# A change to a kernel

A Trainium2 kernel in raw Bass. Each change is traced through the code before it is run; then its result is given, and at the end why.

## The inputs

From the reference program:

~~~python
D_MODEL = 1024
BATCH = 1
SEQ = 512
DEPTH = 1
ATTN_WIDTH = D_MODEL // 2
ATTN_HEAD_DIM = 64
ATTN_QK_DIM = ATTN_HEAD_DIM // 2
ATTN_HEADS = ATTN_WIDTH // ATTN_HEAD_DIM
POOL_WIDTH = D_MODEL // 4
POOL_WINDOWS = (2, 4, 8, 16)
POOL_GROUPS = len(POOL_WINDOWS)
POOL_GROUP_DIM = POOL_WIDTH // POOL_GROUPS
CONV_WIDTH = D_MODEL // 4
CONV_GROUPS = 4
CONV_K = 3
MIX_WIDTH = ATTN_WIDTH + POOL_WIDTH + CONV_WIDTH
IN_WIDTH = 3 * ATTN_WIDTH + POOL_WIDTH + 3 * CONV_WIDTH
D_FF = ((8 * D_MODEL // 3 + 255) // 256) * 256
Q_BLOCK = 128
EPS = 1e-6
N_MEM = 256
BLOCK = 128
FOX_HEADS = 8
FOX_HD = 64
SWA_HEADS = 8
SWA_KV_HEADS = 2
SWA_HD = 64
WINDOW = 128
MEM_HEADS = 4
MEM_HD = 128
N_BRANCH = 3
PEER_HEADS = 8
N_KEYS = 128
N_EXPERTS = N_KEYS * N_KEYS
PEER_QD = 256
PEER_TOPK = 16
PEER_CHUNK = 128
NEG_INF = -1e30
FOX_W = FOX_HEADS * FOX_HD
SWA_W = SWA_HEADS * SWA_HD
SWA_KV_W = SWA_KV_HEADS * SWA_HD
MEM_W = MEM_HEADS * MEM_HD
_drawn_inputs = setup_inputs
def setup_inputs(seed=0):
    out = dict(first_inputs(seed))
    for name, value in second_inputs(seed + 1).items():
        if name != "x":
            out[name + "_2"] = value
    return out
def setup_inputs(seed=0):
    import zlib
    import numpy as np
    out = dict(_drawn_inputs(seed))
    spreads = {}
    factors = {'lambda_q1': 8.0,
     'lambda_k1': 8.0,
     'lambda_q2': 5.238,
     'lambda_k2': 8.0,
     'norm1_g_2': 5.862,
     'b_gate_2': 8.0,
     'fox_q_g_2': 8.0,
     'fox_k_g_2': 8.0,
     'swa_q_g_2': 8.0,
     'swa_k_g_2': 8.0,
     'swa_sinks_2': 37.2,
     'mem_norm_g_2': 8.0,
     'mem_q_g_2': 8.0,
     'mem_k_g_2': 8.0,
     'norm2_g_2': 40.035}
    for name, (base, spread) in spreads.items():
        noise = np.random.default_rng([zlib.crc32(name.encode()), seed]).standard_normal(out[name].shape)
        drawn = base * np.exp(spread * noise) if base else spread * noise
        out[name] = jnp.asarray(drawn.astype(out[name].dtype))
    for name, factor in factors.items():
        out[name] = (out[name] * factor).astype(out[name].dtype)
    return out
~~~

## The kernel

This version passes the check below. Parts that the changes do not touch are left out, as marked.

~~~python
from contextlib import ExitStack
import concourse.bass as bass
from concourse import mybir
P = 128
T = 512
QT = T // P
D = 1024
KD = D // P
DFF = 2816
FT = DFF // P
FFN_GROUPS = (8, 8, 6)
HEADS = 8
# ... lines 13 to 15 left out
KEYS = 128
TOPK = 16
# ... lines 18 to 20 left out
SLAB = 2048
PARTS = 4
PART = SLAB // PARTS
N_ADA = 6 * D // 256
ADA_FIRST = 8
ADA_LATER_AT = 10
N_MID = 93
# ... lines 28 to 37 stand in the diff
I32 = mybir.dt.int32
ALU = mybir.AluOpType
ACT = mybir.ActivationFunctionType
AX = mybir.AxisListType.X
# ... lines 42 to 50 left out
TABLES = [("ident", 128), ("mean_all", 128), ("mean_64", 128), ("mean_128", 128), ("distance", 896),
          ("pool_recip", 1024), ("causal", 128), ("upto", 512), ("swa_distance", 256), ("swa_mask", 256), ("iota", 128),
          ("iota16", 16)]
TABLE_AT = {}
N_TABLE = 0
# ... lines 56 to 62 stand in the diff
        self.count = {}
# ... lines 64 to 72 stand in the diff
        def sem(name):
            return ctx.enter_context(nc.semaphore(name))
        X = sb("X", [P, KD, T])
        A_hi = sb("A_hi", [P, KD, T], F32R)
        A_lo = sb("A_lo", [P, KD, T], F32R)
        with nc.sbuf_tensor("B_plain", [P, KD, T], F32) as B_plain:
            pass
        B_hi = sb("B_hi", [P, KD, T], F32R)
        with nc.sbuf_tensor("B_lo_plain", [P, KD, T], F32) as B_lo_plain:
            pass
        B_lo = sb("B_lo", [P, KD, T], F32R)
        raw = sb("raw", [P, 2, SLAB])
        with nc.sbuf_tensor("W_plain", [P, 4, SLAB], F32) as W_plain:
            pass
# ... lines 87 to 92 stand in the diff
        mod = sb("mod", [P, 48])
        gs = sb("gs", [P, 2, KD])
        small = sb("small", [P, 56])
# ... lines 96 to 102 stand in the diff
                size *= n
            v = arena[:, start:start + size]
            if len(shape) == 2:
                v = v.rearrange("p (a b) -> p a b", b=shape[1])
            if len(shape) == 3:
                v = v.rearrange("p (a b c) -> p a b c", b=shape[1], c=shape[2])
            return v
        ident, mean_all, mean_64, mean_128 = (tab[:, i * P:(i + 1) * P] for i in range(4))
# ... lines 111 to 124 left out
        upto = at(16384, 512)
# ... lines 126 to 139 left out
        rest_a = at(7168, 2, KEYS)
        cand = at(7424, 2, 256)
        cand_rest = at(7936, 256)
        iota16 = at(8192, TOPK)
# ... lines 144 to 167 stand in the diff
        lin_ready = [sem(f"lin_ready{i}") for i in range(4)]
        lin_free = [sem(f"lin_free{i}") for i in range(4)]
        work_ready = [sem(f"work_ready{i}") for i in range(2)]
# ... lines 171 to 191 left out
        hot_ready, hot_used = sem("hot_ready"), sem("hot_used")
        g_copied, g_stored = sem("g_copied"), [sem("g_stored0"), sem("g_stored1")]
        pair_loaded = [sem("pair_loaded0"), sem("pair_loaded1")]
        gelu_stored = [sem("gelu_stored0"), sem("gelu_stored1")]
# ... lines 196 to 201 stand in the diff
            "ffn": (X, T, lambda k: gs[:, 1, k:k + 1], lambda k: mod[:, 24 + k:25 + k], "A"),
            "final": (X, T, lambda k: c_("g_final", k), None, None),
            "second": (X, T, lambda k: c_("g_norm1", k), None, "A"),
            "mem": (mem_t, MEM, lambda k: c_("g_mem", k), None, "B"),
# ... lines 206 to 253 left out
        def _(sp):
            base = N_ADA + N_MID + PAIRS
            sp.dma_start(c_row, cols_in[:, N_COLS:N_COLS + D]).then_inc(c_loaded, 16)
            for s in range(2):
                sp.dma_start(raw[:, s, :], stream[s, :, :]).then_inc(slab_loaded[s], 16)
            sp.dma_start(X[:, :, :], x_in.rearrange("(k p) t -> p k t", p=P)).then_inc(const_loaded, 16)
            for s in range(4):
                sp.dma_start(W_plain[:, s, :], stream[2 + s, :, :]).then_inc(ada_loaded[s], 16)
            def load_slab(n, place):
                sp.dma_start(raw[:, place, :], stream[n, :, :]).then_inc(slab_loaded[place], 16)
            for s in range(6, ADA_FIRST + 2):
                sp.wait_ge(ada_used, s - 5 if s < ADA_FIRST else s - 1)
                load_slab(s, s % 2)
            for s in range(2, ADA_LATER_AT):
                sp.wait_ge(slab_split, s - 1)
                load_slab(ADA_FIRST + s, s % 2)
            for s in range(ADA_FIRST, N_ADA + 2):
                if s < ADA_FIRST + 2:
                    sp.wait_ge(slab_split, ADA_LATER_AT - 1 + s - ADA_FIRST)
                else:
                    sp.wait_ge(ada_used, s - 1)
                load_slab(ADA_LATER_AT + s, s % 2)
            tail = (base - N_ADA) % 2
            with sp.Fori(N_ADA + ADA_LATER_AT + 2, base - tail - 1, 2) as s:
                for j in range(2):
                    sp.wait_ge(slab_split, s + (j - 1 - N_ADA))
                    sp.dma_start(raw[:, j, :], stream[s + j, :, :]).then_inc(slab_loaded[j], 16)
            for s in range(base - tail, base):
                sp.wait_ge(slab_split, s - 1 - N_ADA)
                sp.dma_start(raw[:, s % 2, :], stream[s, :, :]).then_inc(slab_loaded[s % 2], 16)
            def value_slab(s, j):
                slot = (base + j) % 2
                sp.wait_ge(slab_split, s + (j + base - N_ADA - 1))
                sp.dma_start(raw[:, slot, :], stream[s + (base + j), :, :]).then_inc(slab_loaded[slot], 16)
            def pair(s, j):
                if isinstance(s, int):
                    sp.wait_ge(g_stored[j], 8 * GB)
                    sp.wait_ge(g_stored[1 - j], 8 * GB)
# ... lines 292 to 298 stand in the diff
            for j in range(2):
                value_slab(0, j)
            for j in range(2):
                pair(0, j)
            with sp.Fori(2, PAIRS - 1, 2) as s:
# ... lines 304 to 322 stand in the diff
                    pool.wait_ge(slab_used, s + (j - 1))
                def high(part):
                    cols = slice(PART * part, PART * part + PART)
                    pool.tensor_copy(W_hi[:, j, cols], raw[:, j, cols]).then_inc(slab_half, 1)
                def low(part):
                    cols = slice(PART * part, PART * part + PART)
                    pool.wait_ge(slab_half, s * PARTS + (PARTS * j + part + 1))
# ... lines 330 to 336 left out
                low(PARTS - 1).then_inc(slab_split, 1)
            pool.memset(zero[:, :], 0.0).then_inc(zero_ready, 1)
# ... lines 339 to 344 left out
            for s in range(ADA_FIRST, N_ADA):
                pool.wait_ge(slab_loaded[s % 2], 8 * (s - s % 2 + ADA_LATER_AT - 4) + 16)
                w = ada_rows(raw[:, s % 2, :])
                pool.tensor_tensor(w, w, c_rows, ALU.mult).then_inc(ada_times_c, 1)
# ... lines 349 to 359 stand in the diff
            at_ = {"slab": 0, "lin": 0, "work": 0, "turn": 0, "values": 0}
            ready_in = [0, 0, 0, 0]
            mm = pe.matmul
# ... lines 363 to 375 left out
            def slab_done(last):
                tile_signal.append((slab_used, at_["slab"]))
                last.then_inc(slab_used, 1)
# ... lines 379 to 390 left out
            def slab():
                s = at_["slab"]
                at_["slab"] += 1
                pe.wait_ge(slab_split, s + 1)
# ... lines 395 to 402 left out
            def w_tile(slot, a, n=P):
                return W_hi[:, slot, a:a + n], W_lo[:, slot, a:a + n]
            def act_tile(which, k, a=0, n=T):
                hi, lo = (A_hi, A_lo) if which == "A" else (B_hi, B_lo)
                return hi[:, k, a:a + n], lo[:, k, a:a + n]
            def features_on_partitions(which, n_slabs, kts=KD, n=T, beside=iter(())):
                for _ in range(n_slabs):
                    slot = slab()
# ... lines 411 to 416 left out
            def behind_split(which, ks=range(KD), waits=range(KD), n_slabs=1, stride=256):
                slots = [slab() for _ in range(n_slabs)]
                per_slab = stride // P
                banks = [lin() for _ in range(n_slabs * per_slab)]
                for k in ks:
                    if k in waits:
                        take(lo_ready)
                    for i, b in enumerate(banks):
                        lh, ll = w_tile(slots[i // per_slab], stride * k + P * (i % per_slab))
                        rh, rl = act_tile(which, k)
# ... lines 427 to 433 left out
                                tile_signal.append((slab_used, at_["slab"] - n_slabs + 1 + i // per_slab))
                                last.then_inc(slab_used, 1)
            def tokens_on_partitions(which, n_slabs, blocks, first=0, width=256, beside=iter(())):
                for _ in range(n_slabs):
                    if width == 256:
                        slot = slab()
                    else:
                        slot = (N_ADA + at_["slab"] - 1) % 2
# ... lines 442 to 467 left out
            def attention(kind):
# ... lines 469 to 486 left out
                            queries, keys_ = act_tile("B", h // 2, P * q, P), act_tile("A", h // 2)
# ... lines 488 to 504 left out
                def values(u):
# ... lines 506 to 521 left out
                    for i in range(2 * per_head * q, 2 * per_head * (q + 1)):
# ... lines 523 to 527 left out
                        to = bank[gate["bank"]][:, :]
                        (lh, ll), (rh, rl) = w_tile(gate["slot"], 256 * k + P * (m % 2)), act_tile("A", k)
# ... lines 530 to 585 left out
            for br in BRANCHES:
# ... lines 587 to 592 left out
                        lin_done(product(bank[b][:, 0:HEADS], [(act_tile("A", k, P * q, P),
                                                                (wf_hi[:, k, :], wf_lo[:, k, :]))
                                                               for k in range(KD)]), b)
                    stage()
                elif br == "swa":
                    slot = slab()
                    b = lin()
                    lin_done(product(bank[b][:, :], [(w_tile(slot, 256 * k), act_tile("A", k))
                                                     for k in range(KD)]), b)
# ... lines 602 to 616 left out
                slot = slab()
                for m in range(4):
                    b = lin()
                    last = product(bank[b][:, :], [(w_tile(slot, 512 * k + P * m), act_tile("B", k))
                                                   for k in range(4)])
# ... lines 622 to 633 left out
            def u_half(s, odd, j, before=N_MID, token=None):
                slot = (N_ADA + before + odd + (s if isinstance(s, int) else 0)) % 2
# ... lines 636 to 646 stand in the diff
                        token(k)
            def u_slabs(first, n):
                for s in range(first, first + n):
                    for j in range(2):
                        u_half(s, 0, j)
            for h in range(HEADS):
# ... lines 653 to 657 left out
                for q in range(QT):
# ... lines 659 to 664 left out
                    if q in (1, 2):
                        u_half(h, 0, q - 1, before=at_["slab"] - h)
# ... lines 667 to 711 stand in the diff
            outputs_of(PAIRS - 2, 1, final=True)
        @block.scalar
        def _(act):
# ... lines 715 to 717 left out
            def step(ins):
                own[0] += 1
                ins.then_inc(act_step, 1)
                act.wait_ge(act_step, own[0])
            def stage_end():
                act.drain().then_inc(act_stage, 1)
                take(dve_stage)
            def load(to, name):
                a, b = TABLE_AT[name]
                act.dma_start(to, tables_in[:, a:b]).then_inc(table_loaded, 16)
# ... lines 728 to 759 left out
            def norm(name):
                src, n, _, shift, to = NORMS[name]
# ... lines 762 to 792 left out
            def attention(kind):
# ... lines 794 to 800 left out
                for u in range(len(us) + 3):
                    if u < len(us):
                        h, q = us[u]
                        w = P * (a["k1"](q) - a["k0"](q))
                        for p in range(a["parts"]):
# ... lines 806 to 814 left out
                            act.activation(p_place(kind, u, p, turn0)[:, 0:w], L_SLOTS[kind][i % places][:, 0:w],
                                           ACT.Exp, scale=-1.0, bias=small[:, 24 + i % places:25 + i % places],
                                           accum_out=small[:, 28 + i % 4:29 + i % 4]).then_inc(exp_ready, 1)
# ... lines 818 to 987 left out
            act.drain().then_inc(act_stage, 1)
            take(dve_stage)
            act.dma_start(keys.rearrange("p i k -> p (i k)"), keys_in).then_inc(table_loaded, 16)
# ... lines 991 to 994 left out
            act.drain().then_inc(act_stage, 1)
            def gelus(s, odd=0, tokens=None):
                p = (s + odd) % 2 if isinstance(s, int) else odd % 2
                out_ = gelu_out[:, 2 * p:2 * p + 2, :]
                for j in range(2):
                    if tokens:
                        tokens(j)
                    if j == 0:
                        act.wait_ge(a_ready, s + (odd + 1))
                        if not isinstance(s, int) or s >= 2:
                            act.wait_ge(gelu_stored[p], s * 8 + (odd - p) * 8)
# ... lines 1006 to 1015 stand in the diff
                    n = w + QT * (h - 1) - 1
                    act.wait_ge(work_ready[n % 2], n // 2 + 1)
                for half in range(2):
                    copy_to(peer_q[:, h % 2, half, :])
                gelus(h)
            at_["work"] += QT * HEADS
            take(small_ready)
            act.activation(eq[:, 512:1024], eq[:, 0:512], ACT.Exp).then_inc(small_done, 1)
# ... lines 1024 to 1030 stand in the diff
                act.activation(picks_t[:, :, P * q:P * q + P],
                               bank[6 + n % 2][:, 0:3 * P].rearrange("p (i t) -> p i t", i=3), ACT.Copy)\
# ... lines 1033 to 1045 stand in the diff
                            j = per_half * half + 4 * i
                            act.wait_ge(hot_used, t + (GT * q + j + 8))
                            act.activation(stage[:, :, bass.ds(t + j, 4)],
                                           bank[4 + j // 4 % 2][:, :].rearrange("p (t e) -> p e t", t=4), ACT.Copy)\
                                .then_inc(g_copied, 4)
                    for odd in range(2):
                        gelus(s, first + odd, lambda j: tokens(2 * odd + j))
# ... lines 1053 to 1071 stand in the diff
            at_ = {"tile": 0, "work": 0, "turn": 0, "exp": 0, "normed": 0}
            own = [0]
            def step(ins):
                own[0] += 1
                ins.then_inc(dve_step, 1)
                dve.wait_ge(dve_step, own[0])
            def stage_end():
                dve.drain().then_inc(dve_stage, 1)
                take(act_stage)
# ... lines 1081 to 1097 left out
            def rest(k, source, to, first, n=T, followed=True):
                take(hi_ready)
                hi, lo = (A_hi, A_lo) if to == "A" else (B_hi, B_lo)
# ... lines 1101 to 1106 left out
            def norm(name, before=None):
                src, n, gain, shift, to = NORMS[name]
# ... lines 1109 to 1111 left out
                hi, lo = (A_hi, A_lo) if to == "A" else (B_hi, B_lo)
# ... lines 1113 to 1151 left out
            def attention(kind):
# ... lines 1153 to 1156 left out
                def logits(u):
# ... lines 1158 to 1167 left out
                    for p in range(a["parts"]):
# ... lines 1169 to 1175 left out
                        first, times = 3.0e38, -1.0
# ... lines 1177 to 1180 left out
                        elif kind == "swa":
                            bias, first = swa_bias[:, h % 2, 256 - w:256], small[:, 48 + h:49 + h]
# ... lines 1183 to 1187 left out
                def normalise(u):
# ... lines 1189 to 1207 left out
                    else:
                        dve.tensor_scalar(S[4 + u % 2][:, 0:w], p0[:, 0:w], inv, None, ALU.mult).then_inc(p_ready, 1)
# ... lines 1210 to 1220 left out
            for h in range(HEADS):
                rows = slice(64 * (h % 2), 64 * (h % 2) + 64)
                dve.memset(small[rows, 12 + h // 2:13 + h // 2], -(2.0 ** (h + 1)) * 32 ** -0.5)
            def ada_product(s):
                if 2 <= s < 6:
                    dve.wait_ge(ada_loaded[s - 2], 16)
                else:
                    dve.wait_ge(slab_loaded[s % 2], 16 if s < 2 else 32)
                w = ada_rows(ada_place(s))
                dve.tensor_tensor(w, w, c_rows, ALU.mult).then_inc(ada_times_c, 1)
# ... lines 1231 to 1242 left out
            dve.tensor_scalar(small[:, 48:56], c_("sinks", 0, 8), -1.0, None, ALU.mult)
            dve.tensor_scalar(small[:, 17:18], c_("g_swa_q"), HD ** -0.5, None, ALU.mult)
            dve.tensor_scalar(small[:, 18:19], c_("g_mem_q"), P ** -0.5, None, ALU.mult)
# ... lines 1246 to 1251 stand in the diff
                a = 8 + 24 * i
                return dve.scalar_tensor_tensor(out=gs[:, i, :], in0=mod[:, a:a + 8], scalar=1.0, in1=c_(g, 0, 8),
                                                op0=ALU.add, op1=ALU.mult)
# ... lines 1255 to 1277 left out
            step(dve.drain())
            for i in range(2):
# ... lines 1280 to 1286 left out
                dve.tensor_tensor(y, y, b_gate_t[:, i, :], ALU.mult).then_inc(whole_ready, 1)
# ... lines 1288 to 1290 left out
            for g in range(2):
# ... lines 1292 to 1298 left out
                for r, sums in ((0, a), (1, b)):
                    rows = slice(64 * r, 64 * r + 64)
# ... lines 1301 to 1417 left out
            for h in range(HEADS):
                skip(2)
                for q in range(QT):
                    b, n = work()
                    c = cand[:, q % 2, :]
                    first, second = (top_v[:, q, h, TOPK * i:TOPK * i + TOPK] for i in range(2))
# ... lines 1424 to 1428 left out
                    dve.tensor_tensor(c.rearrange("p (i j) -> p i j", i=TOPK),
                                      first.unsqueeze(2).to_broadcast([P, TOPK, TOPK]),
                                      second_psum.unsqueeze(1).to_broadcast([P, TOPK, TOPK]),
                                      ALU.add).then_inc(work_free[b], 1)
# ... lines 1433 to 1452 left out
            dve.tensor_copy(iota16_psum, iota16)
            dve.tensor_scalar(iwu[:, 0, :], si, 4, None, ALU.logical_shift_right)
            step(dve.tensor_scalar(iwu[:, 1, :], si, 15, None, ALU.bitwise_and))
# ... lines 1456 to 1477 stand in the diff
                                  gelu_in[:, j, :].rearrange("p (i q t) -> p i q t", i=2, q=GB),
# ... lines 1479 to 1496 stand in the diff
    a = w.reshape(k, P, w.shape[1]).transpose(1, 0, 2).reshape(P, -1)
    out = np.zeros((P, SLAB), np.float32)
    out[:, :a.shape[1]] = a
    return out
def _stream(i):
    import numpy as np
    slabs = []
    def columns(w, first=0, last=None):
        for a in range(first, w.shape[1] if last is None else last, 256):
            slabs.append(_slab(w[:, a:a + 256]))
    ada = i["w_ada"][0].T.reshape(N_ADA, 2, P, D).transpose(0, 2, 1, 3).reshape(N_ADA, P, SLAB)
# ... lines 1508 to 1550 left out
def _columns(i):
# ... lines 1552 to 1554 left out
    def rows(a):
# ... lines 1556 to 1570 left out
    return np.ascontiguousarray(np.concatenate([parts[n] for n, _ in COLS] + [rows(i["c"])], 1))
# ... lines 1572 to 1589 left out
    return np.ascontiguousarray(np.concatenate([out[n].astype(np.float32) for n, _ in TABLES], 1))
def kernel(**inputs):
# ... lines 1592 to 1594 left out
    i = {k: np.asarray(v) for k, v in inputs.items()}
    keys_t = np.stack([i["peer_keys1_2"][0], i["peer_keys2_2"][0]], 1).reshape(16, KEYS, P).transpose(2, 0, 1)\
# ... lines 1597 to 1606 stand in the diff
~~~

## The check

Each version is built for the chip and then run in the instruction-level simulator with its race detector on. The run must end, and the outputs must be finite and agree with the reference within bounds. A version can fail by a data race, a semaphore race, a deadlock, NaN or inf, wrong values, a read of memory that it has not written, or a refusal by the build. The simulator fills memory that was never written with NaN and refuses most reads of bytes that still belong to an earlier tile. The race detector takes semaphore waits and drains, with what follows from them, as order. Queue order serves between TensorE's matmuls and transposes, except in the row-tile case below; on another engine it does not order a compute instruction's write after an earlier compute instruction's read, whatever the distance. It also counts as data races, when nothing orders them, two engines on one PSUM bank and 32-partition quadrant, reads included; two matmuls from different row tiles of one tiling mode into one bank and quadrant; and two Pool instructions in which different Q7 cores both read or both write the same 16 partitions, the cores being counted from each operand's start partition. A wait on an engine's compute instruction covers its earlier compute instructions. Most reads of SBUF or PSUM bytes last written under another tensor's name are refused, padding included.

## Change 1, to the kernel above

~~~diff
--- before.py
+++ after.py
@@ -28,10 +28,17 @@
 IN_PARTS = N_MID + N_MID % 2
 PAIRS = KEYS // 2
 GT = 64
-GB = T // GT
-U_PICKS, U_TOKENS, U_BETWEEN = 8, 4, 2
-assert HEADS + U_PICKS + GB * (U_TOKENS + U_BETWEEN) == PAIRS and GT % (8 * U_TOKENS) == 0
+TD = T - P
+GB = TD // GT
+U_PICKS = 8
+U_BLOCKS = ((8, 0), (8, 0), (8, 0), (8, 0), (8, 0), (4, 4))
+assert HEADS + U_PICKS + sum(a + b for a, b in U_BLOCKS) == PAIRS and len(U_BLOCKS) == GB and GB % 2 == 0
 U_AT = HEADS + U_PICKS
+HOT_AT = N_MID + U_AT
+SLOTS = 128
+DOTS, DOT_TOKENS = 8, 20
+assert SLOTS // DOTS * DOT_TOKENS == TD - GT
+V_GATHERS = SLOTS // PAIRS
 F32 = mybir.dt.float32
 F32R = mybir.dt.float32r
 U32 = mybir.dt.uint32
@@ -56,7 +63,7 @@
 for _name, _width in TABLES:
     TABLE_AT[_name] = (N_TABLE, N_TABLE + _width)
     N_TABLE += _width
-ARENA = 19170
+ARENA = 18944
 class Taken:
     def __init__(self, eng):
         self.eng = eng
@@ -64,9 +71,9 @@
     def take(self, sem, k=1):
         self.count[sem.name] = self.count.get(sem.name, 0) + k
         self.eng.wait_ge(sem, self.count[sem.name])
-def build(nc, x_in, stream, cols_in, tables_in, mem_in, keys_in, out):
+def build(nc, x_in, stream, cols_in, tables_in, mem_in, keys_in, u_rows, v_rows, out):
     g_dram = nc.dram_tensor("gates_dram", [GB, P, KEYS, GT], F32, kind="Internal").ap()
-    gelu_dram = nc.dram_tensor("gelu_dram", [PAIRS, P, 2 * T], F32, kind="Internal").ap()
+    gelu_dram = nc.dram_tensor("gelu_dram", [PAIRS, P, 2, TD], F32, kind="Internal").ap()
     with ExitStack() as ctx:
         def sb(name, shape, dt=F32):
             return ctx.enter_context(nc.sbuf_tensor(name, shape, dt))
@@ -87,6 +94,7 @@
         W_hi = sb("W_hi", [P, 2, SLAB], F32R)
         W_lo = sb("W_lo", [P, 2, SLAB], F32R)
         tab = sb("tab", [P, 512])
+        ident_r = sb("ident_r", [P, P], F32R)
         col = sb("col", [P, N_COLS])
         wf_hi = sb("wf_hi", [P, KD, HEADS], F32R)
         wf_lo = sb("wf_lo", [P, KD, HEADS], F32R)
@@ -96,7 +104,8 @@
         zero = sb("zero", [P, 1])
         beat = sb("beat", [P, 1])
         arena = sb("arena", [P, ARENA])
-        bank = [ctx.enter_context(nc.psum_tensor(f"bank{i}", [P, 512], F32)) for i in range(8)]
+        two_banks = [ctx.enter_context(nc.psum_tensor(f"banks{2 * i}", [P, 1024], F32)) for i in range(4)]
+        bank = [two_banks[i // 2][:, 512 * (i % 2):512 * (i % 2) + 512] for i in range(8)]
         def at(start, *shape):
             size = 1
             for n in shape:
@@ -144,24 +153,29 @@
         sel = at(3072, 2, QT, P)
         iota_psum = bank[0][:, 0:KEYS]
         iota16_psum = bank[0][:, KEYS:KEYS + TOPK]
-        top_f = [bank[1 + q // 2][:, 256 * (q % 2):256 * (q % 2) + 256].rearrange("p (h s) -> p h s", h=HEADS)
+        top_f = [bank[2 + q // 2][:, 256 * (q % 2):256 * (q % 2) + 256].rearrange("p (h s) -> p h s", h=HEADS)
                  for q in range(QT)]
         eq = at(8720, 2048)
         picks = at(10768, QT, 3, P)
         iw = at(2048, 2, QT * P)
-        picks_t = at(16384, 3, T)
+        picks_t = at(16384, 3, TD)
+        index, dots, gates = at(17536, P), at(17664, P), at(17792, P)
+        h_rows, y_rows = two_banks[1], two_banks[3]
         iota = at(17920, KEYS)
-        hot = at(18048, 4, 2, KEYS)
+        hot = at(17920, 4, 2, KEYS)
         g_stage = at(0, 2, KEYS * GT)
         gate_t = [(B_plain if i < 4 else B_lo_plain)[:, 4 + i % 4, :] for i in range(KD)]
-        gelu_in, g_in, prod = at(0, 2, 2 * T), at(2048, 2, 2 * T), at(4096, 2, 2 * T)
+        gelu_in, g_in, prod = at(0, 2, 2 * TD), at(2048, 2, 2 * TD), at(4096, 2, 2 * TD)
         gelu_out = B_plain[:, 0:4, :]
+        u_got = [B_lo_plain[:, 2 * i:2 * i + 2, :].rearrange("p a b -> p (a b)") for i in range(4)]
+        v_got = [at(8192 + D * i, D) for i in range(4)]
+        y_tok = at(12288, QT, D)
         slab_loaded = [sem("slab_loaded0"), sem("slab_loaded1")]
         ada_loaded = [sem(f"ada_loaded{i}") for i in range(4)]
         ada_used = sem("ada_used")
         ada_times_c = sem("ada_times_c")
         zero_ready = sem("zero_ready")
-        slab_half = sem("slab_half")
+        slab_half, v_half = sem("slab_half"), sem("v_half")
         slab_split = sem("slab_split")
         slab_used = sem("slab_used")
         const_loaded, table_loaded = sem("const_loaded"), sem("table_loaded")
@@ -196,6 +210,13 @@
         a_ready, gelu_ready, act_ready = sem("a_ready"), sem("gelu_ready"), sem("act_ready")
         act_hi_ready, act_lo_ready = sem("act_hi_ready"), sem("act_lo_ready")
         x_done, stored = sem("x_done"), sem("stored")
+        index_ready = sem("index_ready")
+        u_gathered, v_gathered = [sem(f"u_gathered{i}") for i in range(4)], [sem(f"v_gathered{i}") for i in range(4)]
+        u_dotted, v_added = sem("u_dotted"), sem("v_added")
+        rows_ready = sem("rows_ready")
+        dots_gelu = sem("dots_gelu")
+        x_rows_ready = sem("x_rows_ready")
+        block_done = sem("block_done")
         block = ctx.enter_context(nc.Block())
         NORMS = {
             "first": (X, T, lambda k: gs[:, 0, k:k + 1], lambda k: mod[:, k:k + 1], "A"),
@@ -292,7 +313,8 @@
                 else:
                     sp.wait_ge(act_ready, s + (j - 1))
                 sp.wait_ge(gelu_stored[j], s * 8 + 16)
-                sp.dma_start(gelu_in[:, j, :], gelu_dram[s + j, :, :]).then_inc(pair_loaded[j], 16)
+                sp.dma_start(gelu_in[:, j, :], gelu_dram[s + j, :, :, :].rearrange("p i t -> p (i t)"))\
+                    .then_inc(pair_loaded[j], 16)
                 sp.dma_start(g_in[:, j, :].rearrange("p (q x) -> p q x", q=GB),
                              g_dram[:, :, bass.ds(s * 2 + 2 * j, 2), :].rearrange("q p e t -> p q (e t)"))\
                     .then_inc(pair_loaded[j], 16)
@@ -304,19 +326,22 @@
                 for j in range(2):
                     value_slab(s, j)
                     pair(s, j)
-            sp.wait_ge(x_done, 1)
-            sp.dma_start(out.rearrange("(k p) t -> p k t", p=P), X[:, :, :]).then_inc(stored, 16)
-            sp.wait_ge(stored, 16)
+            for n, q in enumerate((QT - 1, *range(QT - 1))):
+                sp.wait_ge(x_done, 2 * n + 2)
+                sp.dma_start(out[P * q:P * q + P, :], y_tok[:, q, :]).then_inc(stored, 16)
+            sp.wait_ge(stored, 16 * QT)
         @block.gpsimd
         def _(pool):
-            def split_whole(s, j, ada=N_ADA - 4):
-                pool.wait_ge(slab_loaded[j], s * 8 + (8 * ada + 16))
-                pool.wait_ge(slab_used, s + (j - 1))
-                pool.tensor_tensor(beat[:, :], zero[:, :], zero[:, :], ALU.add)
+            def low_of(s):
+                pool.tensor_tensor(W_lo[:, s % 2, :], raw[:, s % 2, :], W_hi[:, s % 2, :].bitcast(F32), ALU.subtract)\
+                    .then_inc(slab_split, 1)
+            def split_whole(s):
+                j = s % 2
+                pool.wait_ge(slab_loaded[j], (s - j) * 8 + (8 * (N_ADA - 4) + 16))
+                pool.wait_ge(slab_used, s - 1)
                 pool.tensor_copy(W_hi[:, j, :], raw[:, j, :]).then_inc(slab_half, 1)
-                pool.wait_ge(slab_half, s + (IN_PARTS * (PARTS - 1) + j + 1))
-                pool.tensor_tensor(W_lo[:, j, :], raw[:, j, :], W_hi[:, j, :].bitcast(F32), ALU.subtract)\
-                    .then_inc(slab_split, 1)
+                pool.wait_ge(slab_half, s + (IN_PARTS * (PARTS - 1) + 1))
+                low_of(s)
             def split(s, j, ada=N_ADA - 4):
                 pool.wait_ge(slab_loaded[j], s * 8 + (8 * ada + 16))
                 if not isinstance(s, int) or s >= 2:
@@ -349,11 +374,31 @@
             with pool.Fori(ADA_LATER_AT, IN_PARTS - 1, 2) as s:
                 for j in range(2):
                     split(s, j)
-            with pool.Fori(IN_PARTS, n - n % 2 - 1, 2) as s:
-                for j in range(2):
-                    split_whole(s, j)
-            if n % 2:
-                split_whole(n - 1, 0)
+            def gather(k, got, rows, gathered, used):
+                if k >= 4:
+                    pool.wait_ge(used, k - 3)
+                pool.indirect_dma_start(got[k % 4], None, rows, bass.IndirectOffsetOnAxis(ap=index[:, k:k + 1].bitcast(U32), axis=0))\
+                    .then_inc(gathered[k % 4], 16)
+            n_u = 0
+            for s in range(IN_PARTS, N_MID + PAIRS + 2):
+                split_whole(s)
+                if s >= HOT_AT and n_u < SLOTS:
+                    if s == HOT_AT:
+                        pool.wait_ge(index_ready, 1)
+                    upto = min(SLOTS, (s - HOT_AT) * 8 * DOTS // DOT_TOKENS + 3)
+                    for k in range(n_u, upto):
+                        gather(k, u_got, u_rows, u_gathered, u_dotted)
+                    n_u = upto
+            assert n_u == SLOTS
+            for i in range(2):
+                pool.wait_ge(g_stored[i], 8 * GB)
+            for s in range(N_MID + PAIRS + 1, N_MID + 2 * PAIRS + 1):
+                if N_MID + PAIRS + 2 <= s < n:
+                    pool.wait_ge(v_half, s - (N_MID + PAIRS + 1))
+                    low_of(s)
+                k = V_GATHERS * (s - (N_MID + PAIRS + 1))
+                for i in range(V_GATHERS):
+                    gather(k + i, v_got, v_rows, v_gathered, v_added)
         @block.tensor
         def _(pe):
             take = Taken(pe).take
@@ -636,11 +681,12 @@
                 pe.wait_ge(slab_split, s + (odd + before + 1))
                 if not isinstance(s, int) or s + odd > 0:
                     pe.wait_ge(gelu_ready, s * 2 + (2 * odd + j - 1))
+                to = bank[6 + j][:, 0:TD]
                 for k in range(KD):
-                    (lh, ll), (rh, rl) = w_tile(slot, D * j + P * k), act_tile("A", k)
-                    mm(bank[6 + j][:, :], lh, rh, start=k == 0, stop=False)
-                    mm(bank[6 + j][:, :], lh, rl, start=False, stop=False)
-                    last = mm(bank[6 + j][:, :], ll, rh, start=False, stop=k == KD - 1)
+                    (lh, ll), (rh, rl) = w_tile(slot, D * j + P * k), act_tile("A", k, 0, TD)
+                    mm(to, lh, rh, start=k == 0, stop=False)
+                    mm(to, lh, rl, start=False, stop=False)
+                    last = mm(to, ll, rh, start=False, stop=k == KD - 1)
                     if k == KD - 1:
                         last.then_inc(slab_used if j else a_ready, 1)
                     if token:
@@ -667,45 +713,70 @@
                 at_["slab"] += 1
             u_slabs(HEADS, U_PICKS)
             stage()
-            for q in range(QT):
+            for k in range(KD):
+                hi, lo = act_tile("A", k, TD, P)
+                to = h_rows[:, P * k:P * k + P]
+                mm(to, hi, ident_r[:, :], start=True, stop=False, skip_group_check=True)
+                last = mm(to, lo, ident_r[:, :], start=False, stop=True, skip_group_check=True)
+            last.then_inc(rows_ready, 1)
+            for q in range(QT - 1):
                 b = turn()
                 for i in range(3):
                     last = pe.transpose(bank[6 + b][:, P * i:P * i + P], picks[:, q, i, :], ident)
                 last.then_inc(turn_ready[b], 1)
             stage()
             pe.drain().then_inc(hot_used, 4)
-            for q in range(GB):
-                per_half = GT // (2 * U_TOKENS)
-                first = U_AT + (U_TOKENS + U_BETWEEN) * q
-                with pe.Fori(0, U_TOKENS - 1, 2) as s:
+            first = U_AT
+            for q, (with_tokens, between) in enumerate(U_BLOCKS):
+                per_half = GT // (2 * with_tokens)
+                every = KD // per_half
+                with pe.Fori(0, with_tokens - 1, 2) as s:
                     t = s * (2 * per_half)
                     for half in range(4):
                         def token(k):
-                            j = per_half * half + k
+                            if k % every:
+                                return
+                            j = per_half * half + k // every
                             if j % 4 == 0:
                                 pe.wait_ge(g_copied, t + (GT * q + j + 4))
                             pe.wait_ge(hot_ready, t + (GT * q + j + 1))
                             mm(bank[4 + j // 4 % 2][:, P * (j % 4):P * (j % 4) + P], hot[:, j % 4, 0, :],
                                hot[:, j % 4, 1, :], start=True, stop=True).then_inc(hot_used, 1)
                         u_half(s, first + half // 2, half % 2, token=token)
-                u_slabs(first + U_TOKENS, U_BETWEEN)
-            def outputs_of(s, odd, first=False, final=False):
+                u_slabs(first + with_tokens, between)
+                first += with_tokens + between
+            pe.wait_ge(g_copied, TD + 8)
+            pe.wait_ge(gelu_ready, KEYS)
+            pe.wait_ge(u_dotted, SLOTS)
+            for q in (QT - 1, *range(QT - 1)):
+                for m in range(KD):
+                    last = mm(two_banks[q][:, P * m:P * m + P], X[:, m, P * q:P * q + P], ident, start=m % 4 == 0, stop=False,
+                              skip_group_check=True)
+                last.then_inc(x_rows_ready, 1)
+            def outputs_of(s, odd, final=False):
                 slot = (N_ADA + N_MID + PAIRS + odd) % 2
                 pe.wait_ge(slab_split, s + (odd + N_MID + PAIRS + 1))
                 pe.wait_ge(act_lo_ready, s + (odd + 1))
-                for j in range(2):
-                    for m in range(KD):
-                        lh, ll = w_tile(slot, D * j + P * m)
-                        rh, rl = act_tile("B", 4 + 2 * odd + j)
-                        mm(bank[m][:, :], lh, rh, start=first and j == 0, stop=False, skip_group_check=True)
-                        mm(bank[m][:, :], lh, rl, start=False, stop=False, skip_group_check=True)
-                        last = mm(bank[m][:, :], ll, rh, start=False, stop=final and j == 1, skip_group_check=True)
-                last.then_inc(slab_used, 1)
-            pe.wait_ge(g_copied, T + 8)
-            pe.wait_ge(gelu_ready, KEYS)
-            outputs_of(0, 0, first=True)
-            outputs_of(0, 1)
-            with pe.Fori(2, PAIRS - 3, 2) as s:
+                def part(q, half, j):
+                    to = two_banks[q][:, 512 * half:512 * half + 512]
+                    lh, ll = act_tile("B", 4 + 2 * odd + j, P * q, P)
+                    rh, rl = w_tile(slot, D * j + 512 * half, 512)
+                    mm(to, lh, rh, start=False, stop=False, skip_group_check=True)
+                    mm(to, ll, rh, start=False, stop=False, skip_group_check=True)
+                    return mm(to, lh, rl, start=False, stop=final and j == 1, skip_group_check=True)
+                if final:
+                    for q in range(QT - 1):
+                        for half in range(2):
+                            for j in range(2):
+                                last = part(q, half, j)
+                        last.then_inc(block_done, 1)
+                else:
+                    for j in range(2):
+                        for q in range(QT - 1):
+                            for half in range(2):
+                                last = part(q, half, j)
+                    last.then_inc(slab_used, 1)
+            with pe.Fori(0, PAIRS - 3, 2) as s:
                 for odd in range(2):
                     outputs_of(s, odd)
             outputs_of(PAIRS - 2, 0)
@@ -1006,10 +1077,9 @@
                     else:
                         n = 2 * s + 2 + N_MID - HEADS if isinstance(s, int) and s < HEADS else s + (odd + 1 + N_MID)
                         act.wait_ge(slab_used, n)
-                    act.activation(out_[:, j, :], bank[6 + j][:, :], ACT.Gelu).then_inc(gelu_ready, 1)
+                    act.activation(out_[:, j, 0:TD], bank[6 + j][:, 0:TD], ACT.Gelu).then_inc(gelu_ready, 1)
                 act.wait_ge(gelu_ready, s * 2 + (2 * odd + 2))
-                act.dma_start(gelu_dram[s + odd, :, :], out_.rearrange("p j t -> p (j t)"))\
-                    .then_inc(gelu_stored[p], 16)
+                act.dma_start(gelu_dram[s + odd, :, :, :], out_[:, :, 0:TD]).then_inc(gelu_stored[p], 16)
             w = at_["work"]
             for h in range(HEADS):
                 if h >= 2:
@@ -1024,7 +1094,7 @@
             for s in range(HEADS, HEADS + U_PICKS):
                 gelus(s)
             stage_end()
-            for q in range(QT):
+            for q in range(QT - 1):
                 n = at_["turn"]
                 at_["turn"] += 1
                 act.wait_ge(turn_ready[n % 2], n // 2 + 1)
@@ -1033,13 +1103,13 @@
                     .then_inc(turn_free[n % 2], 1)
             stage_end()
             act.drain().then_inc(g_copied, 8)
-            for q in range(GB):
+            first = U_AT
+            for q, (with_tokens, between) in enumerate(U_BLOCKS):
                 if q >= 2:
                     act.wait_ge(g_stored[q % 2], 16 * (q // 2))
                 stage = g_stage[:, q % 2, :].rearrange("p (e t) -> p e t", t=GT)
-                per_half = GT // (2 * U_TOKENS)
-                first = U_AT + (U_TOKENS + U_BETWEEN) * q
-                with act.Fori(0, U_TOKENS - 1, 2) as s:
+                per_half = GT // (2 * with_tokens)
+                with act.Fori(0, with_tokens - 1, 2) as s:
                     t = s * (2 * per_half)
                     def tokens(half):
                         for i in range(per_half // 4):
@@ -1053,19 +1123,35 @@
                 act.wait_ge(g_copied, 8 + GT * (q + 1))
                 act.dma_start(g_dram[q].rearrange("p e t -> p (e t)"), g_stage[:, q % 2, :])\
                     .then_inc(g_stored[q % 2], 16)
-                for s in range(first + U_TOKENS, first + U_TOKENS + U_BETWEEN):
+                for s in range(first + with_tokens, first + with_tokens + between):
                     gelus(s)
+                first += with_tokens + between
+            act.wait_ge(u_dotted, SLOTS)
+            act.activation(dots, dots, ACT.Gelu).then_inc(dots_gelu, 1)
+            def high(s, j):
+                slab = s + (j + N_MID + PAIRS)
+                slot = (N_MID + PAIRS + j) % 2
+                act.wait_ge(slab_loaded[slot], s * 8 + (8 * (N_MID + PAIRS + j - slot + N_ADA - 4) + 16))
+                act.wait_ge(slab_used, slab - 1)
+                act.activation(W_hi[:, slot, :], raw[:, slot, :], ACT.Copy).then_inc(v_half, 1)
             def operand(s, j):
                 act.wait_ge(act_ready, s + (j + 1))
                 if not isinstance(s, int):
                     act.wait_ge(slab_used, s + (j + N_MID + PAIRS - 1))
-                act.activation(B_hi[:, 4 + 2 * j:6 + 2 * j, :], prod[:, j, :].rearrange("p (i t) -> p i t", i=2),
+                act.activation(B_hi[:, 4 + 2 * j:6 + 2 * j, 0:TD], prod[:, j, :].rearrange("p (i t) -> p i t", i=2),
                                ACT.Copy).then_inc(act_hi_ready, 1)
             for j in range(2):
                 operand(0, j)
             with act.Fori(2, PAIRS - 1, 2) as s:
                 for j in range(2):
+                    high(s, j)
                     operand(s, j)
+            act.wait_ge(v_added, SLOTS)
+            act.activation(y_tok[:, QT - 1, 0:512], bank[6][:, :], ACT.Copy).then_inc(x_done, 1)
+            for q in range(QT - 1):
+                act.wait_ge(block_done, q + 1)
+                act.wait_ge(x_done, 2 * q + 2)
+                act.activation(y_tok[:, q, 0:512], bank[2 * q][:, :], ACT.Copy).then_inc(x_done, 1)
         @block.vector
         def _(dve):
             take = Taken(dve).take
@@ -1246,6 +1332,7 @@
             take(small_done, 2)
             step(dve.tensor_tensor(small[:, 7:8], small[:, 5:6], small[:, 4:5], ALU.subtract))
             dve.tensor_scalar(small[:, 6:7], small[:, 7:8], -LAMBDA_INIT, None, ALU.add)
+            dve.tensor_copy(ident_r[:, :], ident)
             dve.tensor_tensor(wf_lo[:, :, :], c_("w_forget", 0, 64).rearrange("p (k h) -> p k h", k=KD),
                               wf_hi[:, :, :].bitcast(F32), ALU.subtract)
             def gain(i, g):
@@ -1456,22 +1543,41 @@
             for q in range(QT):
                 dve.tensor_copy(top_f[q], top_iu[:, q, :, :])
             step(dve.tensor_copy(sel.rearrange("p i q s -> p (i q s)"), iwu.rearrange("p i s -> p (i s)")))
-            for q in range(QT):
+            for q in (QT - 1, *range(QT - 1)):
                 for i in range(2):
                     step(dve.tensor_tensor(eq3, sel[:, i, q, :].unsqueeze(2).to_broadcast([P, P, TOPK]),
                                            iota16_psum.unsqueeze(1).to_broadcast([P, P, TOPK]), ALU.is_equal))
                     step(dve.tensor_tensor(eq4, eq4, top_f[q][:, :, TOPK * i:TOPK * i + TOPK].unsqueeze(2)
                                            .to_broadcast([P, HEADS, TOPK, TOPK]), ALU.mult))
                     step(dve.tensor_reduce(picks[:, q, i, :], eq3, AX, ALU.add))
-            stage_end()
-            stage_end()
-            with dve.Fori(0, T - 3, 4) as t:
+                if q == QT - 1:
+                    step(dve.scalar_tensor_tensor(out=dots, in0=picks[:, q, 0, :], scalar=float(KEYS), in1=picks[:, q, 1, :],
+                                                  op0=ALU.mult, op1=ALU.add))
+                    dve.tensor_copy(index.bitcast(U32), dots).then_inc(index_ready, 1)
+                    dve.tensor_copy(gates, picks[:, q, 2, :])
+            stage_end()
+            stage_end()
+            def one_hot(t, j):
+                dve.wait_ge(hot_used, t + (j + 1))
+                dve.tensor_scalar(hot[:, j % 4, 0, :], iota_psum, picks_t[:, 0, bass.ds(t + j, 1)], None, ALU.is_equal)
+                dve.tensor_scalar(hot[:, j % 4, 1, :], iota_psum, picks_t[:, 1, bass.ds(t + j, 1)],
+                                  picks_t[:, 2, bass.ds(t + j, 1)], ALU.is_equal, ALU.mult)\
+                    .then_inc(hot_ready, 1)
+            def dot(k, c):
+                dve.wait_ge(u_gathered[c % 4], k * 4 + (16 * (c // 4) + 16))
+                dve.scalar_tensor_tensor(out=u_got[c % 4], in0=u_got[c % 4], scalar=1.0, in1=h_rows[:, :], op0=ALU.mult,
+                                         op1=ALU.mult, accum_out=dots[:, bass.ds(k + c, 1)]).then_inc(u_dotted, 1)
+            dve.wait_ge(rows_ready, 1)
+            with dve.Fori(0, SLOTS // DOTS, 1) as n:
+                c = 0
+                for j in range(DOT_TOKENS):
+                    one_hot(n * DOT_TOKENS, j)
+                    if (j + 1) * DOTS // DOT_TOKENS > c:
+                        dot(n * DOTS, c)
+                        c += 1
+            with dve.Fori(TD - GT, TD - 3, 4) as t:
                 for j in range(4):
-                    dve.wait_ge(hot_used, t + (j + 1))
-                    dve.tensor_scalar(hot[:, j, 0, :], iota_psum, picks_t[:, 0, bass.ds(t + j, 1)], None, ALU.is_equal)
-                    dve.tensor_scalar(hot[:, j, 1, :], iota_psum, picks_t[:, 1, bass.ds(t + j, 1)],
-                                      picks_t[:, 2, bass.ds(t + j, 1)], ALU.is_equal, ALU.mult)\
-                        .then_inc(hot_ready, 1)
+                    one_hot(t, j)
             def gated(s, j):
                 dve.wait_ge(pair_loaded[j], s * 16 + 32)
                 dve.tensor_tensor(prod[:, j, :].rearrange("p (i q t) -> p i q t", i=2, q=GB),
@@ -1479,18 +1585,35 @@
                                   g_in[:, j, :].rearrange("p (q i t) -> p i q t", i=2, q=GB), ALU.mult)\
                     .then_inc(act_ready, 1)
                 dve.wait_ge(act_hi_ready, s + (j + 1))
-                dve.tensor_tensor(B_lo[:, 4 + 2 * j:6 + 2 * j, :], prod[:, j, :].rearrange("p (i t) -> p i t", i=2),
-                                  B_hi[:, 4 + 2 * j:6 + 2 * j, :].bitcast(F32), ALU.subtract)\
+                dve.tensor_tensor(B_lo[:, 4 + 2 * j:6 + 2 * j, 0:TD], prod[:, j, :].rearrange("p (i t) -> p i t", i=2),
+                                  B_hi[:, 4 + 2 * j:6 + 2 * j, 0:TD].bitcast(F32), ALU.subtract)\
                     .then_inc(act_lo_ready, 1)
+            def add_rows(s, j):
+                for i in range(V_GATHERS):
+                    k = s * V_GATHERS + (V_GATHERS * j + i)
+                    c = V_GATHERS * j + i
+                    dve.wait_ge(v_gathered[c], s * (8 * V_GATHERS // 2) + 16)
+                    dve.wait_ge(v_added, k)
+                    dve.scalar_tensor_tensor(out=y_rows[:, :], in0=v_got[c], scalar=dots[:, bass.ds(k, 1)], in1=y_rows[:, :],
+                                             op0=ALU.mult, op1=ALU.add).then_inc(v_added, 1)
+            dve.wait_ge(dots_gelu, 1)
+            step(dve.tensor_tensor(dots, dots, gates, ALU.mult))
             for j in range(2):
                 gated(0, j)
+            dve.wait_ge(x_rows_ready, 1)
+            for j in range(2):
+                add_rows(0, j)
             with dve.Fori(2, PAIRS - 1, 2) as s:
                 for j in range(2):
                     gated(s, j)
-            dve.wait_ge(slab_used, N_MID + 2 * PAIRS)
-            for m in range(KD):
-                dve.tensor_tensor(X[:, m, :], bank[m][:, :], X[:, m, :], ALU.add)
-            dve.drain().then_inc(x_done, 1)
+                    add_rows(s, j)
+            dve.wait_ge(v_added, SLOTS)
+            dve.wait_ge(x_done, 1)
+            dve.tensor_copy(y_tok[:, QT - 1, 512:1024], bank[7][:, :]).then_inc(x_done, 1)
+            for q in range(QT - 1):
+                dve.wait_ge(block_done, q + 1)
+                dve.wait_ge(x_done, 2 * q + 3)
+                dve.tensor_copy(y_tok[:, q, 512:1024], bank[2 * q + 1][:, :]).then_inc(x_done, 1)
 def _slab(w):
     import numpy as np
     k = w.shape[0] // P
@@ -1597,10 +1720,11 @@
         .reshape(P, 16 * KEYS)
     arrays = {"x_t": np.ascontiguousarray(i["x"][0].T), "weights": _stream(i), "columns": _columns(i),
               "tables": _tables(), "mem_t_in": np.ascontiguousarray(i["mem_2"][0].T),
-              "keys_t": np.ascontiguousarray(keys_t)}
+              "keys_t": np.ascontiguousarray(keys_t), "u_rows": np.ascontiguousarray(i["peer_u_2"][0]),
+              "v_rows": np.ascontiguousarray(i["peer_v_2"][0])}
     nc = bacc.Bacc("TRN2", target_bir_lowering=False, num_devices=1)
     args = [nc.dram_tensor(n, a.shape, F32, kind="ExternalInput").ap() for n, a in arrays.items()]
-    out = nc.dram_tensor("out_t", (D, T), F32, kind="ExternalOutput").ap()
+    out = nc.dram_tensor("out", (T, D), F32, kind="ExternalOutput").ap()
     build(nc, *args, out)
     r = run_bass_kernel_spmd(nc, [arrays], core_ids=[0])
-    return np.ascontiguousarray(r.results[0]["out_t"].T)[None]
+    return np.asarray(r.results[0]["out"])[None]
~~~

### Trace

1. The hunks, in order.
- Constants: TD=384, GB=6, `U_BLOCKS`, HOT_AT=109, SLOTS=128, V_GATHERS=2. ARENA shrinks to 18944.
- `u_rows`/`v_rows` inputs; `gelu_dram` becomes [PAIRS,P,2,TD]; new `ident_r`.
- PSUM becomes four `two_banks`; `top_f` moves to banks 2-3; `index`, `dots`, `gates`, `h_rows`, `y_rows`, `u_got`, `v_got`, `y_tok` appear; `hot` moves to 17920.
- New semaphores.
- SP: pair load shape, token-major output stores.
- Pool: `split_whole` unrolled, its `beat` removed, gathers, `low_of` behind `v_half`.
- PE: TD-wide u products, row transposes, token-major outputs seeded with X.
- ACT: TD widths, `high`, gelu of dots, final copies.
- DVE: index, dots, `add_rows`, final copies.
- Host: arrays and output layout.

2. Constants. 8+8+(5·8+8)=64=PAIRS. 128//8·20=320=384-64. Block starts are 16, 24, ..., 56, all even, so the slot parity in `gelus` and `u_half` holds. Every assert holds.

3. Arena. `picks_t` runs 16384..17536, `index` to 17664, `dots` to 17792, `gates` to 17920, `hot` to 18944, which is ARENA. `hot` covers `iota`, but `one_hot` reads `iota_psum`, copied before two `stage_end()` calls. The arena loses 904 bytes per partition and `ident_r` adds 512, so space does not grow. Left-out `at` lines cannot be checked against the new end.

4. Does any gather overwrite live data? `u_got` is all of `B_lo_plain`. The first gather waits `index_ready`, raised by DVE in the picks stage, after the branches. Later DVE writes B_lo[4:8] in `gated`; between lie all dots, then `dve.wait_ge(dots_gelu, 1)`, which ACT raises after `act.wait_ge(u_dotted, SLOTS)`. That supplies the semaphore order, and PE reads only what DVE wrote under the `B_lo` name. `v_got` at 8192..12288 lies on `g_stage`; Pool waits `g_stored[i]` ≥ 48, and three stores each give 48. `y_tok` at 12288..16384 is written after `v_added`, which follows the same waits.

5. Pool's split counts. At s=94 `slab_half` is 376 before the copy; the wait is 94+94·3+1=377, met by that copy. `slab_loaded` for slab s asks (s-j)·8+176; ACT's `high` gives the same formula for slab 159. Slabs 157 and 158 are split by Pool; `high(2,0)` is 159, matching `low_of(159)` with `v_half` ≥ 1. Fori to s=62 reaches slab 220. `n` is defined out of sight; 221 fits all the printed loops.
Overwriting W_hi is held by `slab_used` ≥ slab-1, here 158, meaning slab 157 is consumed. W_lo is written after `v_half`, which carries that order. Removed `beat` carried no wait of its own; both waits remain.

6. Can Pool's u gathers deadlock against dots? At s=109+m Pool issues up to floor(3.2m)+3. For m=1, k=5 needs `u_dotted` 2. Dot 1 follows one-hot 4, which needs `hot_used` 5: the initial 4 plus token 0, in slab 109, already split. For m=40, k=127 needs 124 dots, about token 310, inside slabs already split. Conversely split 109+m needs slab 107+m used, hence tokens below 8(m-1); at most 3.2(m-1) dots precede these, and 3.2(m-1)+3 gathers were issued. No cycle. m=40 makes n_u=128, so that assert holds.

7. u semaphore arithmetic. The dot waits `k*4+16*(c//4)+16`; at n=1, c=5, slot 13 is the fourth gather on semaphore 1: 32+16+16=64. Gather k waits for dot k-4, so each semaphore has one DMA outstanding.

8. Token blocks. With 8 slabs, per_half=4 and every=2, giving 8 tokens a slab; with 4 slabs, per_half=8, giving 16. PE and ACT use the same t. Token j waits `g_copied` ≥ j+4 with 8 preset, so the bank's old four are out. The final `g_copied` is 392, which PE awaits.

9. PSUM ownership. PE writes h_rows in banks 2-3 after `stage()`; its body is left out, but the transposes of `picks` beside it depend on the same order. Each start clears one bank's bits only after the prior column group has finished, harmless by the Trainium skill's PSUM page (bits are cleared, data stays). X rows take all banks only after `g_copied`, `gelu_ready` ≥128 and `u_dotted` ≥128; the last `hot_ready` covers DVE's bank 0 reads. With `start=m%4==0`, columns 128..511 find clear bits and overwrite. Outputs then accumulate with start=False onto set bits.

10. Operands. Dot and `add_rows` each take one PSUM tensor and one SBUF tensor, meeting the skill's PSUM page limit of one PSUM input for VectorE; y_rows is fp32. The dot's `accum_out` is assumed to sum; its builder semantics are not stated. Index is converted to U32 from exact values below 16384; its DMA reads it after `index_ready`. `dots` is rewritten only after the drains in `stage_end`.

11. Does the V phase close in a ring? `add_rows(0,1)` needs gathers 2,3, issued after `low_of(159)`, needing `high(2,0)`, needing `slab_used` 158, that is `outputs_of(0,0)`. This needs `act_lo_ready` 1 from `gated(0,0)`, ahead on DVE, and X rows. For pair p, `low_of(158+p)` needs ACT past `operand` of pair p, fed by `gated(p)`, which DVE places before `add_rows(p)`; outputs p-1 need `low_of(156+p)`, earlier on Pool. Progress holds. At s=221 gathers 126 and 127 go out without a low. The wait 8s+16 at s=62 is 512 = 32 DMAs of 16.

12. Outputs. The stationary B tile gives tokens on partitions, moving value rows give 512 features; three products match the old set. Shapes of g_in (6·128=768), gelu_in and prod agree in (i q t). The final call raises `block_done`, and the old `slab_used` total wait is gone with its reader; the highest remaining wait, 219, is reachable.

13. `x_done` alternates: ACT 1, DVE waits 1 and makes 2, ACT waits 2, DVE waits 3, up to 8. SP's 2n+2 fits the order 3,0,1,2. Every value has one possible incrementer. Bank 6 and bank 7 copies follow `v_added` 128.

14. Weighing. No printed line yields a fault. The riskiest access is DVE's write of B_lo over the `u_got` slots, closed by `dve.wait_ge(dots_gelu, 1)`. Residual risk sits in unseen arena users and the accumulator form. The forecast is a pass.

Verdict before the run: it passes the check (chance of passing: 77 in 100).

### Result

The version passed the check. It also gave the right result on a Trainium2 chip.

## Why change 1 passed

A near version failed with a semaphore race:

~~~text
SemaphoreRace: Activation (I-13999) increments semaphore 109:slab_half from 441 to 442 and is not ordered after Pool (I-1312)'s wait for it >= 441, which can be met by Pool (I-1310) (incremented it to 441) and also by this update: on hardware the wait may pass after either.
~~~

From that version to this one:

~~~diff
--- before.py
+++ after.py
@@ -176,5 +176,5 @@
         ada_times_c = sem("ada_times_c")
         zero_ready = sem("zero_ready")
-        slab_half = sem("slab_half")
+        slab_half, v_half = sem("slab_half"), sem("v_half")
         slab_split = sem("slab_split")
         slab_used = sem("slab_used")
@@ -334,5 +334,4 @@
         def _(pool):
             def low_of(s):
-                pool.wait_ge(slab_half, s + (IN_PARTS * (PARTS - 1) + 1))
                 pool.tensor_tensor(W_lo[:, s % 2, :], raw[:, s % 2, :], W_hi[:, s % 2, :].bitcast(F32), ALU.subtract)\
                     .then_inc(slab_split, 1)
@@ -342,4 +341,5 @@
                 pool.wait_ge(slab_used, s - 1)
                 pool.tensor_copy(W_hi[:, j, :], raw[:, j, :]).then_inc(slab_half, 1)
+                pool.wait_ge(slab_half, s + (IN_PARTS * (PARTS - 1) + 1))
                 low_of(s)
             def split(s, j, ada=N_ADA - 4):
@@ -393,8 +393,9 @@
             for i in range(2):
                 pool.wait_ge(g_stored[i], 8 * GB)
-            for s in range(N_MID + PAIRS + 2, N_MID + 2 * PAIRS + 2):
-                if s < n:
+            for s in range(N_MID + PAIRS + 1, N_MID + 2 * PAIRS + 1):
+                if N_MID + PAIRS + 2 <= s < n:
+                    pool.wait_ge(v_half, s - (N_MID + PAIRS + 1))
                     low_of(s)
-                k = V_GATHERS * (s - (N_MID + PAIRS + 2))
+                k = V_GATHERS * (s - (N_MID + PAIRS + 1))
                 for i in range(V_GATHERS):
                     gather(k + i, v_got, v_rows, v_gathered, v_added)
@@ -750,5 +751,5 @@
             for q in (QT - 1, *range(QT - 1)):
                 for m in range(KD):
-                    last = mm(two_banks[q][:, P * m:P * m + P], X[:, m, P * q:P * q + P], ident, start=True, stop=False,
+                    last = mm(two_banks[q][:, P * m:P * m + P], X[:, m, P * q:P * q + P], ident, start=m % 4 == 0, stop=False,
                               skip_group_check=True)
                 last.then_inc(x_rows_ready, 1)
@@ -1133,5 +1134,5 @@
                 act.wait_ge(slab_loaded[slot], s * 8 + (8 * (N_MID + PAIRS + j - slot + N_ADA - 4) + 16))
                 act.wait_ge(slab_used, slab - 1)
-                act.activation(W_hi[:, slot, :], raw[:, slot, :], ACT.Copy).then_inc(slab_half, 1)
+                act.activation(W_hi[:, slot, :], raw[:, slot, :], ACT.Copy).then_inc(v_half, 1)
             def operand(s, j):
                 act.wait_ge(act_ready, s + (j + 1))
~~~

Slabs 157 and 158 are split by Pool; from 159 on, ACT's `high` writes W_hi and Pool only runs `low_of`. At that handover ACT is held by `act.wait_ge(slab_used, slab - 1)`, which is 158 (slab 157 consumed), and by slab 159's load, which SP issues once `slab_split` is 158 (slab 157 split). Neither waits for Pool's copy of slab 158.

In the near version both engines incremented `slab_half`. Pool's wait in `low_of(158)` is 158+94·3+1=441, the message's number. ACT's increment for slab 159 could land while Pool's copy of 158 was unfinished, so the wait could be met by the wrong increment and would no longer show that the copy of 158 had finished before `low_of(158)` reads W_hi. The message names that pair; a wrong value from it is not run.

Here `high` ends in `.then_inc(v_half, 1)`, so `slab_half` counts only Pool copies and `v_half` only ACT copies. `pool.wait_ge(v_half, s - (N_MID + PAIRS + 1))` asks 1 at s=159, the first `high`. The kernel before the change had every `slab_half` increment on Pool.

The deciding rule, that an increment which a wait did not count, and which could also meet that wait in place of a counted one, must be ordered after that wait or after the increments that the wait counted, is the one behind the message.

The trace in hindsight. The forecast was right, on a partial account. Step 5 came nearest: it recounted 377 at s=94 and paired `high(2,0)` with `low_of(159)` through `v_half` ≥ 1. It never asked whether the two engines' increments could meet each other's waits; step 13 made that test only for `x_done`. Step 14 named the `B_lo` write over `u_got` as riskiest, another place than the near version's fault.

Step 3 left unseen `at` lines open, step 5 took `n` as 221 from printed loops, and step 10 assumed `accum_out` sums. The simulator pass and the chip run settle these for this kernel's values and placement.

To carry over. When a change moves part of a counted job to a second engine, check for each wait on that counter whether the new engine's increment can arrive before the increment the wait was meant for; here a separate semaphore per producing engine closed it.
